# A change to a kernel

A Trainium2 kernel in Tile. Each change is traced through the code before it is run; then its result is given, and at the end why.

## The inputs

From the reference program:

~~~python
D_MODEL = 1024
BATCH = 1
SEQ = 1024
DEPTH = 2
GRID_W = 64
CTX_LEN = 256
W_CONV = D_MODEL
W_LRU = D_MODEL
W_EVEN = W_CONV + W_LRU
N_LRU_HEADS = 8
LRU_HEAD_DIM = W_LRU // N_LRU_HEADS
CONV_WIDTH = 31
CONV_PAD = (15, 15)
SHORT_CONV_WIDTH = 4
SHORT_CONV_PAD = (2, 1)
LRU_C = 8.0
W_POOL = 2 * D_MODEL
POOL_WINDOWS = (2, 4, 8, 16)
N_POOL_GROUPS = len(POOL_WINDOWS)
POOL_GROUP_DIM = W_POOL // N_POOL_GROUPS
N_EVEN = (DEPTH + 1) // 2
N_ODD = DEPTH // 2
RMS_EPS = 1e-6
LN_EPS = 1e-5
kernel_name = "hybrid_conv_rglru_pool_prefix_dit"
_drawn_inputs = setup_inputs
def setup_inputs(seed: int = 0) -> dict:
    key = jax.random.key(seed)
    ks = jax.random.split(key, 32)
    f32 = jnp.float32
    def nrm(k, shape, s):
        return s * jax.random.normal(k, shape, f32)
    ua = jax.random.uniform(ks[20], (N_EVEN, 2, W_LRU), f32, 0.9, 0.999)
    pa = ua ** (1.0 / LRU_C)
    lam = jnp.log(pa) - jnp.log1p(-pa)
    return {
        "x": nrm(ks[0], (BATCH, SEQ, D_MODEL), 1.0),
        "c": nrm(ks[1], (BATCH, D_MODEL), 1.0),
        "ctx": nrm(ks[2], (BATCH, CTX_LEN, D_MODEL), 1.0),
        "c_ctx": nrm(ks[3], (D_MODEL,), 1.0),
        "norm_g": 1.0 + nrm(ks[4], (DEPTH, D_MODEL), 0.1),
        "mod_w": nrm(ks[5], (DEPTH, D_MODEL, 3 * D_MODEL), 0.5 * D_MODEL ** -0.5),
        "mod_b": nrm(ks[6], (DEPTH, 3 * D_MODEL), 0.02),
        "ev_w_in": nrm(ks[7], (N_EVEN, D_MODEL, 3 * W_CONV + 2 * W_LRU), D_MODEL ** -0.5),
        "ev_conv_w": nrm(ks[8], (N_EVEN, CONV_WIDTH, W_CONV), CONV_WIDTH ** -0.5),
        "ev_conv_b": nrm(ks[9], (N_EVEN, W_CONV), 0.02),
        "ev_ln_g": 1.0 + nrm(ks[10], (N_EVEN, W_CONV), 0.1),
        "ev_ln_b": nrm(ks[11], (N_EVEN, W_CONV), 0.02),
        "ev_sconv_w": nrm(ks[12], (N_EVEN, SHORT_CONV_WIDTH, W_LRU), SHORT_CONV_WIDTH ** -0.5),
        "ev_sconv_b": nrm(ks[13], (N_EVEN, W_LRU), 0.02),
        "ev_w_r": nrm(ks[14], (N_EVEN, 2, N_LRU_HEADS, LRU_HEAD_DIM, LRU_HEAD_DIM), LRU_HEAD_DIM ** -0.5),
        "ev_b_r": nrm(ks[15], (N_EVEN, 2, W_LRU), 0.02),
        "ev_w_i": nrm(ks[16], (N_EVEN, 2, N_LRU_HEADS, LRU_HEAD_DIM, LRU_HEAD_DIM), LRU_HEAD_DIM ** -0.5),
        "ev_b_i": nrm(ks[17], (N_EVEN, 2, W_LRU), 0.02),
        "ev_lam": lam,
        "ev_w_out": nrm(ks[18], (N_EVEN, W_EVEN, D_MODEL), W_EVEN ** -0.5),
        "od_w_in": nrm(ks[21], (N_ODD, D_MODEL, 2 * W_POOL), D_MODEL ** -0.5),
        "od_w_grp": nrm(ks[22], (N_ODD, N_POOL_GROUPS, POOL_GROUP_DIM, POOL_GROUP_DIM), POOL_GROUP_DIM ** -0.5),
        "od_scale": 1.0 + nrm(ks[23], (N_ODD, W_POOL), 0.1),
        "od_w_out": nrm(ks[24], (N_ODD, W_POOL, D_MODEL), W_POOL ** -0.5),
        "final_g": 1.0 + nrm(ks[25], (D_MODEL,), 0.1),
    }
def setup_inputs(seed=0):
    import zlib
    import numpy as np
    out = dict(_drawn_inputs(seed))
    spreads = {}
    factors = {'ctx': 9.584,
     'ev_conv_b': 8.0,
     'ev_ln_g': 6.256,
     'ev_ln_b': 32.485,
     'ev_b_r': 51.438,
     'ev_b_i': 25.016,
     'od_scale': 3.492}
    for name, (base, spread) in spreads.items():
        noise = np.random.default_rng([zlib.crc32(name.encode()), seed]).standard_normal(out[name].shape)
        drawn = base * np.exp(spread * noise) if base else spread * noise
        out[name] = __import__('jax').numpy.asarray(drawn.astype(out[name].dtype))
    for name, factor in factors.items():
        out[name] = (out[name] * factor).astype(out[name].dtype)
    return out
~~~

## The kernel

This version passes the check below. Parts that the changes do not touch are left out, as marked.

~~~python
from contextlib import ExitStack
import numpy as np
import concourse.bass as bass
import concourse.tile as tile
from concourse import mybir
from concourse._compat import with_exitstack
F32 = mybir.dt.float32
F32R = mybir.dt.float32r
AF = mybir.ActivationFunctionType
ALU = mybir.AluOpType
PSUM = bass.MemoryType.PSUM
P = 128
S = 1024
C = 256
E = C + S
D = 1024
KT = D // P
H = 512
HALF = (slice(0, H), slice(H, S))
ROW = 64
GROUPS = (1, 3, 2, 0)
WINDOWS = tuple(2 << g for g in GROUPS)
# ... lines 23 to 39 left out
KD = 6
KR = KT - KD
KW = 4 // ((KR + 1) // 2)
BOPS = ("b11", "t1", "t2", "b21", "t3", "b22", "t4")
@with_exitstack
def body(ctx, tc, xT, ctxT, cc, ccol, modT, modW, win, gw, wout, wu, grp, wg, wo1, small, edge, ident, outT):
    nc = tc.nc
    mult, add, sub = ALU.mult, ALU.add, ALU.subtract
    base = ctx.enter_context(tc.tile_pool(name="base", bufs=1))
    dpool = ctx.enter_context(tc.tile_pool(name="dpool", bufs=16))
    xpool = ctx.enter_context(tc.tile_pool(name="xpool", bufs=KT))
    wpool = ctx.enter_context(tc.tile_pool(name="wpool", bufs=2))
    tpool = ctx.enter_context(tc.tile_pool(name="tpool", bufs=4))
    apool = ctx.enter_context(tc.tile_pool(name="apool", bufs=2))
    pm = ctx.enter_context(tc.tile_pool(name="pm", bufs=4, space=PSUM))
# ... lines 55 to 60 stand in the diff
    def dtile(name, dt=F32):
        return dpool.tile([P, S], dt, tag="d", name=name)
    def xtile(name, dt=F32):
        return xpool.tile([P, S], dt, tag="x", name=name)
    def ttile(name):
        return tpool.tile([P, H], F32, tag="t", name=name)
    def atile(name):
        return apool.tile([P, NR * PW], F32, tag="acc", name=name)
    def psum(name):
        return pm.tile([P, H], F32, tag="mm", name=name)
    def wide(name):
        return pc.tile([P, S], F32, tag="xb", name=name)
# ... lines 73 to 77 left out
    def split(src, hi, lo, eng):
        return (nc.scalar.copy(hi, src),
                eng.tensor_tensor(out=lo, in0=src, in1=hi.bitcast(F32), op=sub))
    chain = [None]
    def load(out, src):
        with ExitStack() as lctx:
            if chain[0] is not None:
                lctx.enter_context(tc.issue_after(chain[0].ins))
            d = nc.sync.dma_start(out, src)
            if chain[0] is not None:
                chain[0] = d
    def wload(src, name, eng, n=D, out=None):
        raw = wpool.tile([P, n], F32, tag="wr", name=f"wr_{name}")
        load(raw, src)
        if out is None:
            hi = wpool.tile([P, n], F32R, tag="wh", name=f"wh_{name}")
            lo = wpool.tile([P, n], F32R, tag="wl", name=f"wl_{name}")
        else:
            hi, lo = out(f"wh_{name}", F32R), out(f"wl_{name}", F32R)
        split(raw, hi, lo, eng)
        return hi, lo
    def mm3_steps(ps, w, xs, cols, ks=KT):
        hi, lo = w
        xh, xl = xs
# ... lines 102 to 107 left out
    def mm3(ps, w, xs, cols, ks=KT):
        for _ in mm3_steps(ps, w, xs, cols, ks):
            pass
# ... lines 111 to 148 left out
        ps = psum(f"ms_{name}") if n < H else banks(f"ms_{name}", wn)[0]
# ... lines 150 to 156 left out
        ps, root = banks(f"ms_{name}", wn)
# ... lines 158 to 168 left out
    m0 = base.tile([P, 2, 3 * KT], F32, name="m0")
# ... lines 170 to 173 left out
        for i, vec in enumerate(vecs):
# ... lines 175 to 186 left out
    def fold(g, raw_tile, out_tile, g_tile=None, w_tile=None):
        g_tile = g_tile or dtile
        gh, gl = [], []
        for i in range(2):
            raw = raw_tile(f"graw_{g}_{i}")
            load(raw, grp[g, i])
            th = g_tile(f"gh_{g}_{i}", F32R)
            tl = g_tile(f"gl_{g}_{i}", F32R)
# ... lines 195 to 201 left out
        for kp in range(KT // 2):
            wh, wl = wload(wu[g, kp], f"wu_{g}_{kp}", nc.gpsimd) if w_tile is None else ws[kp]
# ... lines 204 to 242 left out
    hh, hl, ch, cl = [], [], [], []
    with ExitStack() as sctx:
# ... lines 245 to 252 left out
        def raw_tile(name):
            tag = ("wr", "wh", "wl")[raws[0] % 3]
            raws[0] += 1
            return wpool.tile([P, D], F32, tag=tag, name=name)
# ... lines 257 to 265 left out
        def sumsq(acc_, v, n, first, name, eng):
            if first:
                nc.scalar.activation(acc_[:, :n], v, AF.Square)
            else:
                q = ttile(name)
                nc.scalar.activation(q[:, :n], v, AF.Square)
                eng.tensor_tensor(out=acc_[:, :n], in0=acc_[:, :n], in1=q[:, :n], op=add)
        junk = spool.tile([P, D], F32, name="junk")
        def modulation(k):
            for m in (k, KT + k):
                raw = dtile(f"mod0_{m}")
                load(raw, modT[0, m])
                mod_tile(m0, 0, m, raw, (cL, cC), junk)
            mod_scale(m0, a0, 0, k)
        idx = spool.tile([P, P], F32, name="idx")
        ccv = spool.tile([P, KT, 2], F32, name="ccv")
        def mod_row(j):
            ps = psum(f"modr_{j}")[:2, : KR * P]
            for q in range(KT // KW):
                raw = dtile(f"modw_{j}_{q}")
# ... lines 286 to 290 left out
            row = ttile(f"modrow_{j}")[:2, : KR * P]
            nc.scalar.copy(row, ps)
            pst = psum(f"modt_{j}")[:, : 2 * KR].rearrange("p (m c) -> p c m", c=2)
            for e in range(KR):
                nc.tensor.matmul(pst[:, :, e], row[:, e * P : (e + 1) * P], idx[:2, :2], start=True, stop=True)
            ms = slice(j * KT + KD, (j + 1) * KT)
            nc.vector.scalar_tensor_tensor(out=m0[:, :, ms], in0=pst, scalar=1.0 / D,
                                           in1=col(O_MB + ms.start, KR).unsqueeze(1).to_broadcast([P, 2, KR]),
                                           op0=mult, op1=add)
        def modulate(k):
            t = xs[k]
            shift = m0[:, 0, k : k + 1]
            for h in range(2):
                nc.vector.scalar_tensor_tensor(out=t[:, HALF[h]], in0=t[:, HALF[h]], scalar=a0[:, 0, k : k + 1],
# ... lines 305 to 310 stand in the diff
        def modulate_ctx(k):
            i, q4 = k // 4, k % 4
            cs = slice(q4 * C, (q4 + 1) * C)
            nc.gpsimd.tensor_scalar(out=cx[i][:, cs], in0=cx[i][:, cs], scalar1=a0[:, 1, k : k + 1],
                                    scalar2=m0[:, 1, k : k + 1], op0=mult, op1=add)
            ch.append(cth[i][:, cs])
            cl.append(ctl[i][:, cs])
            if q4 == 3:
                split(cx[i], cth[i], ctl[i], nc.gpsimd)
        def x_load(k):
            t = xtile(f"x_{k}")
            load(t, xT[k])
            xs.append(t)
# ... lines 324 to 328 left out
        nc.scalar.activation(ccv, ccv, AF.Silu)
        load(idx, ident)
        for i, t in enumerate((cL, cC)):
# ... lines 332 to 334 left out
            for h in range(2):
                nc.scalar.activation(t[:, HALF[h]], ps[h], AF.Silu, scale=float(D))
# ... lines 337 to 390 left out
    def on(eng, f, *args, **kw):
        with ExitStack() as octx:
            if eng in last:
                octx.enter_context(tc.issue_after(last[eng].ins))
            last[eng] = f(*args, **kw)
        return last[eng]
    def act(*args, **kw):
        return on("act", nc.scalar.activation, *args, **kw)
    def cast(dst, src):
        return on("act", nc.scalar.copy, dst, src)
    def gp(*args, **kw):
        return on("pool", nc.gpsimd.tensor_tensor, *args, **kw)
    def mm3_fixed(ps, w, xs, cols):
        hi, lo = w
        xh, xl = xs
        for k in range(KT):
            kc = slice(k * P, (k + 1) * P)
            on("pe", nc.tensor.matmul, ps, hi[:, kc], xh[k][:, cols], start=(k == 0), stop=False)
            on("pe", nc.tensor.matmul, ps, hi[:, kc], xl[k][:, cols], start=False, stop=False)
            on("pe", nc.tensor.matmul, ps, lo[:, kc], xh[k][:, cols], start=False, stop=(k == KT - 1))
            yield
    def all_of(steps):
        for _ in steps:
            pass
    def raw_load(src, name):
        raw = wpool.tile([P, D], F32, tag="wr", name=f"wr_{name}")
        nc.sync.dma_start(raw, src)
        return raw
    def raw_split(raw, name):
        hi = wpool.tile([P, D], F32R, tag="wh", name=f"wh_{name}")
        lo = wpool.tile([P, D], F32R, tag="wl", name=f"wl_{name}")
        cast(hi, raw)
        gp(out=lo, in0=raw, in1=hi.bitcast(F32), op=sub)
        return hi, lo
    us = []
    NT = 15
    wsum = base.tile([P, KT, NT], F32, name="wsum")
    taps = col(O_CONVW, KT * 31).rearrange("p (j k) -> p j k", k=31)
    nc.vector.tensor_tensor(out=wsum, in0=taps[:, :, 0 : 2 * NT : 2], in1=taps[:, :, 1 : 2 * NT : 2], op=add)
    edges = base.tile([P, KT], F32, name="edges")
# ... lines 431 to 436 stand in the diff
        a, b = max(0, -o), H - max(0, o)
        vec(nc.vector.scalar_tensor_tensor, out=(acc_ if dst is None else dst)[:, a:b], in0=src[:, a + o : b + o],
            scalar=w, in1=acc_[:, a:b], op0=mult, op1=add)
        if dst is not None:
            vec(nc.vector.tensor_copy, out=dst[:, b:], in_=acc_[:, b:])
    def conv(j):
        acc_, late = banks(f"conv{j}", 0)
        ue, uo = us[j][:, 0::2], us[j][:, 1::2]
# ... lines 445 to 448 left out
        vec(nc.vector.tensor_scalar, out=acc_, in0=ue, scalar1=w(15), scalar2=None, op0=mult)
        yield
        vec(nc.vector.tensor_scalar, out=late, in0=uo, scalar1=w(16), scalar2=None, op0=mult)
        yield
        for n in range(NT + 1):
            if n < NT - 1 and n != 7:
                tap(acc_, ue, w(2 * n + 1), n - 7)
                yield
            if n != 8:
                tap(late, uo, w(2 * n), n - 8)
                yield
        if ub is uo:
            edge_sum(j)
            vec(nc.vector.tensor_tensor, out=uo, in0=uo, in1=ue, op=add)
            yield
        tap(acc_, ue, w(2 * NT - 1), NT - 1 - 7, ue)
        yield
        vec(nc.vector.scalar_tensor_tensor, out=acc_, in0=ub, scalar=both(7), in1=ue, op0=mult, op1=sub)
        yield
        vec(nc.vector.scalar_tensor_tensor, out=ue, in0=ue, scalar=bias, in1=late, op0=add, op1=add)
        yield
        vec(nc.vector.scalar_tensor_tensor, out=late[:, : H - 1], in0=ub[:, 1:], scalar=both(8), in1=late[:, 1:],
            op0=mult, op1=sub)
        vec(nc.vector.tensor_copy, out=late[:, H - 1 :], in_=edge_)
        yield
        for i, n in enumerate([n for n in range(NT) if n not in (7, 8)]):
# ... lines 475 to 478 left out
        vec(nc.vector.scalar_tensor_tensor, out=uo, in0=uo, scalar=bias, in1=late, op0=add, op1=add)
# ... lines 480 to 485 left out
    def ln_sums(by=vadd):
        for j in range(summed[0], ended[0]):
            for h in range(2):
                first = us[0][:, HALF[h]] if j == 1 else lnacc[h][:, :H]
                by(out=lnacc[h][:, :H], in0=first, in1=us[j][:, HALF[h]], op=add)
        summed[0] = max(summed[0], ended[0])
    def edge_sum(j):
        vec(nc.vector.scalar_tensor_tensor, out=edge_junk, in0=us[j][:, 1::2][:, H - 8 :], scalar=-1.0,
            in1=taps[:, j, 0:16:2], op0=mult, op1=mult, accum_out=edges[:, j : j + 1])
# ... lines 495 to 497 left out
        vec(nc.vector.tensor_tensor, out=cL[:, HALF[j % 2]], in0=us[j][:, 1::2], in1=us[j][:, 0::2], op=add)
# ... lines 499 to 507 left out
    def fill(n):
        while n > 0:
            try:
                next(going[0])
                n -= 1
            except StopIteration:
                if begun[0] >= whole_[0]:
                    return
                going[0] = conv(begun[0])
                begun[0] += 1
    with ExitStack() as actx:
        upool = actx.enter_context(tc.tile_pool(name="upool", bufs=4, reuse_waits="tile"))
# ... lines 520 to 525 left out
        def other_taps(j, src, dst, between=0):
# ... lines 527 to 549 left out
        def rec_scan(st, d):
            at, iu = st[2][2 * d : 2 * d + 2]
            vec(nc.vector.scalar_tensor_tensor, out=iu, in0=at, scalar=1.0, in1=iu, op0=add, op1=mult)
            if d == 0:
                ctx_, lat = slice(0, C), slice(C, E)
                first = iu[:, C - 1 : C]
            else:
                ctx_, lat = slice(C - 1, None, -1), slice(E - 1, C - 1, -1)
                first = iu[:, 0:1]
# ... lines 559 to 591 left out
        for j in range(KT):
# ... lines 593 to 614 left out
            raw = wpool.tile([P, H], F32, tag="wr", name=f"wr_gw{j}")
# ... lines 616 to 634 left out
            for h in range(2):
# ... lines 636 to 638 left out
                vec(nc.vector.tensor_tensor, out=u[:, HALF[h]], in0=ps, in1=sg[h], op=mult)
            whole_[0] = j + 1
            name = "gb1" if final else f"vg{j + 1}"
            raw = raw_load(win[4 * KT + 1] if final else win[KT + j + 1], name)
            ucn = None
            if not final:
                xc = psum(f"xbc{j + 1}")[:, :C]
                all_of(mm3_fixed(xc, wnext, (ch, cl), slice(0, C)))
                ucn = utile(f"uc{j + 1}")
                first_tap(j + 1, xc, ucn[:, :C])
            fill(3)
# ... lines 650 to 652 left out
            if state is not None:
                for d in range(2):
                    rec_scan(state, d)
                rec_sum(state, gp)
            xb = wide(name if final else f"xb{j + 1}")
            steps = (x for h in range(2) for x in mm3_fixed(xb[:, HALF[h]], wnext, (hh, hl), HALF[h]))
            if state is None:
# ... lines 660 to 665 left out
            for n, _ in enumerate(gate_steps(j, (gwh, gwl), (uh, ul), gates)):
                while done < 16 * (n + 1) // 12:
                    next(steps)
                    done += 1
                if n == 9:
                    w = raw_split(raw, name)
                    rec_input(now, 0)
            all_of(steps)
            fill(19 if state is None else 5 if final else 8)
            state, uc = now, ucn
        gps = {0: [xb[:, h] for h in HALF]}
# ... lines 677 to 684 stand in the diff
                gps[j] = (lambda t: [t[:, h] for h in HALF])(wide(f"gb{j}"))
            else:
                gps[j] = [psum(f"gb{j}_{h}") for h in range(2)]
            for h in range(2):
                all_of(mm3_fixed(gps[j][h], w, (hh, hl), HALF[h]))
        sbs = {}
        def gb_silu(j):
            sbs[j] = [ttile(f"sb{j}_{h}") for h in range(2)]
            for h in range(2):
                act(sbs[j][h], gps[j][h], AF.Silu)
        gb_product(1, w)
        rec_input(state, 1)
        fill(2)
        rec_tanh(state)
        gb_weights(2)
        rec_exp(state)
        gb_product(2, gws[2])
# ... lines 702 to 704 left out
        gb_weights(3)
        gb_silu(0)
        gb_silu(1)
        gb_product(3, gws[3])
        fill(15)
        rec_scan(state, 0)
        raw = raw_load(win[4 * KT + 4], "gb4")
        hi = wpool.tile([P, D], F32R, tag="wh", name="wh_gb4")
        lo = wpool.tile([P, D], F32R, tag="wl", name="wl_gb4")
        cast(hi, raw)
        vec(nc.vector.tensor_tensor, out=lo, in0=raw, in1=hi.bitcast(F32), op=sub)
        gws[4] = hi, lo
        rec_scan(state, 1)
        rec_sum(state, vadd)
        ln_sums()
        at_rest()
    cpool.release()
    vpool = ctx.enter_context(tc.tile_pool(name="vpool", bufs=2, reuse_waits="tile"))
    d2pool = ctx.enter_context(tc.tile_pool(name="d2pool", bufs=16, reuse_waits="tile"))
    def d2tile(name, dt=F32):
        return d2pool.tile([P, S], dt, tag="d2", name=name)
    hpool = ctx.enter_context(tc.tile_pool(name="hpool", bufs=1))
    m1p = hpool.tile([P, 2 * KT, 2], F32, name="m1p")
    cH = hpool.tile([P, H], F32, name="cH")
    def vtile(name):
        return vpool.tile([P, H], F32, tag="v", name=name)
    KH = KT // 2
    def operand(ops, name, alloc, x):
        hi = [alloc(f"{x}_{name}h{i}", F32R) for i in range(2)]
        lo = [alloc(f"{x}_{name}l{i}", F32R) for i in range(2)]
        halves = lambda ts: [t[:, h] for t in ts for h in HALF]
        ops[name] = halves(hi), halves(lo)
    def split_op(ops, name, i, src):
        hi, lo = ops[name]
        return split(src, hi[i], lo[i], nc.vector)
    def block_sums(b11, b12, b21, b22, t3, eng):
        eng.tensor_tensor(out=t3, in0=b22, in1=b12, op=sub)
        eng.tensor_tensor(out=b12, in0=b12, in1=b11, op=sub)
        eng.tensor_tensor(out=b11, in0=b22, in1=b12, op=sub)
        eng.tensor_tensor(out=b21, in0=b21, in1=b11, op=sub)
        return dict(t2=b11, t1=b12, t3=t3, t4=b21, b22=b22)
    loaded = [None]
    def wquad_begin(src, name, ring):
        raw = []
        for i in range(2):
            r = wpool.tile([P, D], F32, tag="wr", name=f"wr_{name}_{i}")
            loaded[0] = nc.sync.dma_start(r, src[i])
            raw.append(r)
        a11, a12 = [raw[0][:, h] for h in HALF]
        a21, a22 = [raw[1][:, h] for h in HALF]
        def op(v, i):
            t = ring(f"wq_{name}_{i}")
            split(v, t[:, HALF[0]], t[:, HALF[1]], nc.vector)
            return t
        s3 = ttile(f"ws_{name}")
        nc.vector.tensor_tensor(out=s3, in0=a11, in1=a21, op=sub)
        nc.vector.tensor_tensor(out=a21, in0=a21, in1=a22, op=add)
        p1, p5 = op(a11, 1), op(a21, 5)
        nc.vector.tensor_tensor(out=a11, in0=a21, in1=a11, op=sub)
        def rest():
            p6, p2, p7 = op(a11, 6), op(a12, 2), op(s3, 7)
            nc.vector.tensor_tensor(out=a12, in0=a12, in1=a11, op=sub)
            p3 = op(a12, 3)
            return p1, p2, p3, op(a22, 4), p5, p6, p7
        return rest
    def wquad(src, name, ring, late=False):
        raw = []
        for i in range(2):
            r = wpool.tile([P, D], F32, tag="wr", name=f"wr_{name}_{i}")
            loaded[0] = nc.sync.dma_start(r, src[i])
            raw.append(r)
        a11, a12 = [raw[0][:, h] for h in HALF]
        a21, a22 = [raw[1][:, h] for h in HALF]
        def op(v, i):
            t = ring(f"wq_{name}_{i}")
            split(v, t[:, HALF[0]], t[:, HALF[1]], nc.vector)
            return t
# ... lines 782 to 800 left out
    def prod(ps, w, op, first, last):
        xh, xl = op
        for k in range(KH):
            hi, lo = w[:, k * P : (k + 1) * P], w[:, H + k * P : H + (k + 1) * P]
            nc.tensor.matmul(ps, hi, xh[k], start=(first and k == 0), stop=False,
                             skip_group_check=not first)
            nc.tensor.matmul(ps, hi, xl[k], start=False, stop=False, skip_group_check=not first)
            mm = nc.tensor.matmul(ps, lo, xh[k], start=False, stop=(k == KH - 1),
                                  skip_group_check=not first)
        return mm
    def quad(w, name, ops, put, ahead=None):
        p1, p2, p3, p4, p5, p6, p7 = w
        a, c, b = psum(f"qa_{name}"), psum(f"qc_{name}"), psum(f"qb_{name}")
        prod(a, p1, ops["b11"], True, False)
        with tc.high_priority(offset=EVAC):
            evac = nc.scalar.copy(b, a)
        prod(c, p5, ops["t1"], True, False)
        with tc.high_priority(offset=EVAC):
            put(1, 1, c, 0)
        prod(b, p6, ops["t2"], False, False)
        with tc.high_priority(offset=EVAC):
            put(0, 1, b, 0)
        prod(a, p2, ops["b21"], False, True)
# ... lines 824 to 826 left out
        if ahead is not None:
            with tc.issue_after(evac.ins):
                w = ahead()
        prod(b, p7, ops["t3"], False, False)
        with tc.high_priority(offset=EVAC):
            put(1, 1, b, 1)
        prod(c, p3, ops["b22"], False, True)
        with tc.high_priority(offset=EVAC):
            put(0, 1, c, 1)
        prod(b, p4, ops["t4"], False, True)
        with tc.high_priority(offset=EVAC):
            put(1, 0, b, None)
        return w
    def keep_part(parts, name, i, x):
        parts[i] = ttile(f"s{i}_{name}")
# ... lines 842 to 877 stand in the diff
        t = vtile(f"xp{m}_{h}")
        nc.sync.dma_start(t, xT[m][:, HALF[h]])
        gp(out=t, in0=t, in1=v, op=add)
        nc.sync.dma_start(x1_part[m][:, HALF[h]], t)
    lnmu, lnsq = {}, {}
    def ln_mean(h):
        lnmu[h], lnsq[h] = banks(f"mu{h}", h)
        on("pe", nc.tensor.matmul, lnmu[h], ones, lnacc[h][:, :H], start=True, stop=True)
    lsq = {}
    def ln_square(j, h):
        v = us[j][:, HALF[h]]
        vec(nc.vector.tensor_tensor, out=v, in0=v, in1=lnmu[h], op=sub)
        if j == 0:
            act(lnsq[h], v, AF.Square)
        else:
            lsq[j, h] = ttile(f"lsq{j}_{h}")
            act(lsq[j, h], v, AF.Square)
    def ln_add(j, h):
        if j > 0:
            vec(nc.vector.tensor_tensor, out=lnacc[h][:, :H] if j == KT - 1 else lnsq[h],
                in0=lnsq[h], in1=lsq.pop((j, h)), op=add)
    lnrt, lnr = {}, {}
    def ln_root(h):
        ps, lnr[h] = banks(f"ms_ln{h}", h)
        on("pe", nc.tensor.matmul, ps, ones, lnacc[h][:, :H], start=True, stop=True)
        lnrt[h] = ttile(f"sq_ln{h}")
        act(lnrt[h], ps, AF.Sqrt, bias=eps_l)
    def ln_scale(h):
        vec(nc.vector.reciprocal, out=lnr[h], in_=lnrt[h])
        for j in range(KT):
            v = us[j][:, HALF[h]]
            vec(nc.vector.tensor_tensor, out=v, in0=v, in1=lnr[h], op=mult)
# ... lines 910 to 970 stand in the diff
            load_c(0, cH, HALF[q])
            for k in range(KT):
                for n in (k, KT + k):
                    raw = ttile(f"mod1_{n}_{q}")
                    nc.sync.dma_start(raw, modT[1, n, :, HALF[q]])
                    nc.vector.scalar_tensor_tensor(out=raw, in0=raw, scalar=1.0, in1=cH, op0=mult, op1=mult,
                                                   accum_out=m1p[:, n, q : q + 1])
                    if q:
                        nc.vector.scalar_tensor_tensor(out=m1[:, 0, n : n + 1], in0=m1p[:, n, 0:1],
                                                       scalar=m1p[:, n, 1:2], in1=col(O_MB + 3 * KT + n),
                                                       op0=add, op1=add)
                if q:
                    mod_scale(m1, a1, 1, k)
                yield
    mods = mod_halves()
    ring_n = 0
    def ring_w(name):
        nonlocal ring_n
        tag = ("wh", "wl", "d", "d")[ring_n % 4]
        ring_n += 1
# ... lines 991 to 1009 stand in the diff
        split_op(ya, "b21", i, b21)
        t1, t2, t3, t4 = b11, ttile(f"yat2_{i}"), b12, b21
        nc.vector.tensor_tensor(out=t1, in0=b12, in1=b11, op=sub)
        nc.vector.tensor_tensor(out=t3, in0=b22, in1=b12, op=sub)
        nc.vector.tensor_tensor(out=t2, in0=b22, in1=t1, op=sub)
        nc.vector.tensor_tensor(out=t4, in0=b21, in1=t2, op=sub)
        split_op(ya, "t2", i, t2)
# ... lines 1017 to 1029 stand in the diff
    nacc = [atile("n1acc0"), atile("n1acc1")]
    def square_acc(acc_, v, first, name):
        if first:
            nc.scalar.activation(acc_, v, AF.Square)
        else:
            q = ttile(name)[:, : v.shape[-1]]
            nc.scalar.activation(q, v, AF.Square)
            nc.vector.tensor_tensor(out=acc_, in0=acc_, in1=q, op=add)
    def woa(m, w, ahead):
        for q in range(2):
            x1[m + q] = xtile(f"x1_{m + q}")
        def put(i, h, x, part):
            v, dr = x1[m + i][:, HALF[h]], x1_part[m + i][:, HALF[h]]
            if part != 1:
                nc.sync.dma_start(v, dr)
            nc.vector.scalar_tensor_tensor(out=v, in0=x, scalar=m0[:, 0, 2 * KT + m + i : 2 * KT + m + i + 1],
                                           in1=v, op0=mult, op1=add)
            if part != 0:
# ... lines 1048 to 1059 stand in the diff
    for f in (fold2, fold2, fold3, fold3):
        next(f)
    for f in (fold2, fold3):
        for _ in f:
            pass
    def ring_x(name):
        return xpool.tile([P, S], F32R, tag="x", name=name)
    first_ring = iter(["wh", "wl", "wh", "wl"])
    def ring_first(name):
        tag = next(first_ring, None)
        return dtile(name, F32R) if tag is None else wpool.tile([P, D], F32R, tag=tag, name=name)
# ... lines 1071 to 1073 left out
    def split_x(name, i, src, shift, eng):
        hi, lo = bx[name]
        if shift is None:
            split(src, hi[i], lo[i], eng)
        else:
            nc.scalar.activation(hi[i], src, AF.Identity, bias=shift)
            nc.vector.scalar_tensor_tensor(out=lo[i], in0=src, scalar=shift, in1=hi[i].bitcast(F32), op0=add, op1=sub)
# ... lines 1081 to 1086 left out
    for name in ("b11", "b21"):
        operand(bx, name, dtile, "x")
    for name in ("t2", "t1", "t3", "b22"):
        operand(bx, name, d2tile, "x")
    operand(bx, "t4", dtile, "x")
    for i in range(KH):
        split_x("b11", i, scaled(0, i), shift(i), None)
    wv0 = v_weights(0, ring_first)
    for i in range(KH):
        b11, b21 = x1[i][:, HALF[0]], scaled(0, KH + i)
        split_x("b21", i, b21, shift(KH + i), None)
        b12, b22 = scaled(1, i), scaled(1, KH + i)
# ... lines 1099 to 1107 left out
    def pool(m, h, vp):
# ... lines 1109 to 1112 left out
        while ww < win_:
# ... lines 1114 to 1123 left out
            step, end = a_, b_
# ... lines 1125 to 1147 left out
    def y_keep(m):
        b11, b12, b21, b22 = y_blocks(m)
# ... lines 1150 to 1155 left out
    def y_operand(ops, part, name, raw_tile, alloc):
        hi, lo = [], []
# ... lines 1158 to 1167 left out
        halves = lambda ts: [t[:, h] for t in ts for h in HALF]
# ... lines 1169 to 1173 left out
                      alloc or (dtile if name in ("b11", "b21", "t4") else d2tile))
    def wo_ring(tags):
        def ring(name):
# ... lines 1177 to 1181 left out
            return wpool.tile([P, D], F32R, tag=tag, name=name)
# ... lines 1183 to 1192 left out
                vp = wpool.tile([P, D], F32, tag=("wh", "wl")[i % 2], name=f"vp{i}")[:, : NR * PW]
# ... lines 1194 to 1249 left out
    def square_fin(m, h, cols, v):
        first = fin[h] is None
# ... lines 1252 to 1256 left out
    def gated(k, v, x):
        return nc.vector.scalar_tensor_tensor(out=v, in0=x, scalar=m1[:, 0, 2 * KT + k : 2 * KT + k + 1],
                                              in1=v, op0=mult, op1=add)
# ... lines 1260 to 1317 left out
    def prod_cols(ps, wp, op, first, last, cols):
        xh, xl = op
        return prod(ps[:, cols], wp, ([v[:, cols] for v in xh], [v[:, cols] for v in xl]), first, last)
    after = [None]
# ... lines 1322 to 1369 left out
    def last_half0(m, w, ahead=None):
# ... lines 1371 to 1393 left out
        with tc.high_priority(offset=EVAC):
            gated(m + 1, y0, b)
            fin_add(HALF[0], square(m + 1, HALF[0]))
            vec = gated(m + 1, y1, b)
# ... lines 1398 to 1400 left out
    wb, _, _ = last_half0(m, wa, ahead)
    _, mm, after[0] = last_half0(m + 2, wb)
    nc.scalar.activation(dsh[:, 0:1], fin[0][:, 0:1], AF.Sqrt)
    fps = [banks(f"fin_ms{h}", h) for h in range(2)]
    first, second = slice(H, H + H // 2), slice(H + H // 2, S)
# ... lines 1406 to 1442 left out
    for _ in out0:
# ... lines 1444 to 1446 left out
        for _ in fin_out(cols, *root):
            pass
def layout(i):
# ... lines 1450 to 1453 left out
    def vec(v):
        v = np.asarray(v)
        return v.reshape(-1, P).T
# ... lines 1457 to 1475 left out
    wout = np.stack([cols(w_out[:D]), cols(w_out[D:])], axis=1)
    od_out = od_out.reshape(2, KT // 2, 2, P, D).transpose(0, 2, 1, 3, 4).reshape(2, D, D)
    wo1 = np.stack([cols(od_out[0]), cols(od_out[1])], axis=1)
    small = np.concatenate([
        conv_w.reshape(31, KT, P).transpose(2, 1, 0).reshape(P, KT * 31),
        vec(i["ev_conv_b"]), vec(i["ev_ln_g"]), vec(i["ev_ln_b"]),
        sconv_w.reshape(4, KT, P).transpose(2, 1, 0).reshape(P, KT * 4),
        vec(i["ev_sconv_b"]), vec(i["ev_b_r"]), vec(i["ev_b_i"]), vec(i["ev_lam"]),
        vec(i["norm_g"]), vec(i["mod_b"]), vec(groups(np.asarray(i["od_scale"]).reshape(2 * D), 0)), vec(i["final_g"]),
    ], axis=1)
    edge = np.ones((4, 16), np.float32)
    for g, w in enumerate(WINDOWS):
# ... lines 1488 to 1493 left out
    return {
        "xT": f(x.T.reshape(KT, P, S)),
# ... lines 1496 to 1501 left out
        "win": f(cols(w_in)),
        "gw": f(gates),
        "wout": f(wout),
        "wu": f(wu),
        "grp": f(grp),
        "wg": f(cols(od_in[:, 2 * D :])),
        "wo1": f(wo1),
        "small": f(small),
        "edge": f(edge),
        "ident": np.eye(P, dtype=np.float32) * np.float32(D),
    }
def kernel(**inputs):
    import concourse.bacc as bacc
    from concourse.bass_utils import run_bass_kernel_spmd
    nc = bacc.Bacc("TRN2", target_bir_lowering=False, num_devices=1)
    arrays, args = layout(inputs), []
    for name, a in arrays.items():
        args.append(nc.dram_tensor(name, a.shape, mybir.dt.from_np(a.dtype), kind="ExternalInput").ap())
    args.append(nc.dram_tensor("outT", (KT, P, S), F32, kind="ExternalOutput").ap())
    with tile.TileContext(nc, schedule_with_timeline_sim=True) as tc:
        body(tc, *args)
    r = run_bass_kernel_spmd(nc, [arrays], core_ids=[0])
    out = np.asarray(r.results[0]["outT"])
    return np.ascontiguousarray(out.reshape(D, S).T).reshape(1, S, D)
~~~

## The check

Each version is built for the chip and then run in the instruction-level simulator with its race detector on. The run must end, and the outputs must be finite and agree with the reference within bounds. A version can fail by a data race, a semaphore race, a deadlock, NaN or inf, wrong values, a read of memory that it has not written, or a refusal by the build. The simulator fills memory that was never written with NaN and refuses most reads of bytes that still belong to an earlier tile. Tile gives a tile its slot at its first write; tiles of one tag take their slots in the order in which the code first writes them, while other ready work may be reordered; a deadlock over slots is found when the kernel is built.

## Change 1, to the kernel above

~~~diff
--- before.py
+++ after.py
@@ -55,6 +55,8 @@
     pc = ctx.enter_context(tc.tile_pool(name="pc", bufs=1, space=PSUM))
     dram = ctx.enter_context(tc.tile_pool(name="dram", bufs=1, space=bass.MemoryType.DRAM))
     wfold = [dram.tile([4, P, KT, P], F32, tag=f"wfold{g}", name=f"wfold{g}") for g in range(4)]
+    h_raw = [dram.tile([P, S], F32, tag=f"h_raw{k}", name=f"h_raw{k}") for k in range(KT)]
+    ga_raw = [dram.tile([P, S], F32, tag=f"ga_raw{j}", name=f"ga_raw{j}") for j in range(KT)]
     yb_raw = [dram.tile([P, S], F32, tag=f"yb_raw{j}", name=f"yb_raw{j}") for j in range(KT)]
     y_raw = [{n: dram.tile([P, 2 * S], F32, tag=f"y_{n}_{p}", name=f"y_{n}_{p}") for n in BOPS} for p in range(2)]
     x1_part = [dram.tile([P, S], F32, tag=f"x1_part{j}", name=f"x1_part{j}") for j in range(KT)]
@@ -305,6 +307,7 @@
                                                in1=rx[h], op0=mult, op1=mult)
             th, tl = dtile(f"h0h_{k}", F32R), dtile(f"h0l_{k}", F32R)
             nc.scalar.activation(th, t, AF.Identity, bias=shift)
+            nc.scalar.dma_start(h_raw[k], t)
             nc.vector.scalar_tensor_tensor(out=tl, in0=t, scalar=shift, in1=th.bitcast(F32), op0=add, op1=sub)
             hh.append(th)
             hl.append(tl)
@@ -431,6 +434,8 @@
     edge_junk = base.tile([P, 8], F32, name="edge_junk")
     lnacc = [atile("lnsum0"), atile("lnsum1")]
     fixed = [True]
+    dsh0 = base.tile([P, KT // 2], F32, name="dsh0")
+    nc.vector.tensor_tensor(out=dsh0, in0=m0[:, 0, KT // 2 : KT], in1=m0[:, 0, : KT // 2], op=sub)
     def vec(f, **kw):
         return on("vec", f, **kw) if fixed[0] else f(**kw)
     def tap(acc_, src, w, o, dst=None):
@@ -677,8 +682,7 @@
         gws = {}
         def gb_weights(j):
             src, name = ((win[4 * KT + j], f"gb{j}") if j < KT else
-                         (wout[j - KT, 1], f"wob{j - KT}") if j < 2 * KT else
-                         (win[2 * KT + (0, KT // 2)[j - 2 * KT]], f"ga{(0, KT // 2)[j - 2 * KT]}"))
+                         (wout[j - KT, 1], f"wob{j - KT}"))
             gws[j] = raw_split(raw_load(src, name), name)
         def gb_product(j, w):
             if j == 4:
@@ -842,36 +846,182 @@
         nc.scalar.copy(parts[i], x)
     def wr_tile(name):
         return wpool.tile([P, D], F32, tag="wr", name=name)
-    bh, bl = [], []
     def gated(n, between):
-        th, tl = d2tile(f"ybh{n}", F32R), d2tile(f"ybl{n}", F32R)
         for h in range(2):
             y = vtile(f"yr{n}_{h}")
             nc.sync.dma_start(y, yb_raw[n][:, HALF[h]])
             vec(nc.vector.tensor_tensor, out=y, in0=y, in1=sbs[n][h], op=mult)
-            cast(th[:, HALF[h]], y)
-            fill(1)
-            vec(nc.vector.tensor_tensor, out=tl[:, HALF[h]], in0=y, in1=th[:, HALF[h]].bitcast(F32), op=sub)
+            nc.sync.dma_start(yb_raw[n][:, HALF[h]], y)
             fill(between)
-        bh.append(th)
-        bl.append(tl)
+    hth, htl, hraw = [], [], []
+    def block_load(i):
+        hraw.append([(d2tile if i < KH - 1 else wr_tile)(f"hraw{i}_{r}") for r in range(2)])
+        for r in range(2):
+            nc.sync.dma_start(hraw[i][r], h_raw[i + r * KH])
+    def block_sum(i):
+        (b11, b12), (b21, b22) = [[t[:, h] for h in HALF] for t in hraw[i]]
+        stt = nc.vector.scalar_tensor_tensor
+        vec(stt, out=b22, in0=b22, scalar=dsh0[:, i : i + 1], in1=b12, op0=add, op1=sub)
+        vec(nc.vector.tensor_tensor, out=b12, in0=b12, in1=b11, op=sub)
+        vec(stt, out=b11, in0=b11, scalar=m0[:, 0, i : i + 1], in1=b22, op0=add, op1=add)
+        vec(stt, out=b21, in0=b21, scalar=m0[:, 0, KH + i : KH + i + 1], in1=b11, op0=add, op1=sub)
+        hth.append([d2tile(f"hth{i}_{r}", F32R) for r in range(2)])
+        for r in range(2):
+            cast(hth[i][r], hraw[i][r])
+    def block_split(i):
+        htl.append([d2tile(f"htl{i}_{r}", F32R) for r in range(2)])
+        for r in range(2):
+            vec(nc.vector.tensor_tensor, out=htl[i][r], in0=hraw[i][r], in1=hth[i][r].bitcast(F32), op=sub)
+    tags = iter(("wh", "wl") * 64)
+    def quad_weights(src, name):
+        raw = []
+        for i in range(2):
+            raw.append(wpool.tile([P, D], F32, tag="wr", name=f"wr_{name}_{i}"))
+            nc.sync.dma_start(raw[i], src[i])
+        a11, a12 = [raw[0][:, h] for h in HALF]
+        a21, a22 = [raw[1][:, h] for h in HALF]
+        def op(v, i):
+            t = wpool.tile([P, D], F32R, tag=next(tags), name=f"wq_{name}_{i}")
+            cast(t[:, HALF[0]], v)
+            gp(out=t[:, HALF[1]], in0=v, in1=t[:, HALF[0]].bitcast(F32), op=sub)
+            return t
+        yield op(a11, 1)
+        gp(out=a21, in0=a21, in1=a22, op=add)
+        yield op(a21, 5)
+        gp(out=a11, in0=a21, in1=a11, op=sub)
+        yield op(a11, 6)
+        yield op(a12, 2)
+        gp(out=a21, in0=a22, in1=a11, op=sub)
+        yield op(a21, 7)
+        gp(out=a12, in0=a12, in1=a11, op=sub)
+        yield op(a12, 3)
+        yield op(a22, 4)
+    QUADS = [("gb", KT - 2)] + [("ga", m) for m in range(0, KT, 2)]
+    stream = (w for what, m in QUADS
+              for w in quad_weights([win[(4 if what == "gb" else 2) * KT + m + i] for i in range(2)], f"{what}{m}q"))
+    ready = []
+    def pull(n=1):
+        for _ in range(n):
+            w = next(stream, None)
+            if w is not None:
+                ready.append(w)
+    def prod_fixed(ps, op, first):
+        w, (xh, xl) = ready.pop(0), hops[op]
+        for k in range(KH):
+            hi, lo = w[:, k * P : (k + 1) * P], w[:, H + k * P : H + (k + 1) * P]
+            for n, (a, x) in enumerate(((hi, xh[k]), (hi, xl[k]), (lo, xh[k]))):
+                on("pe", nc.tensor.matmul, ps, a, x, start=(first and k + n == 0), stop=(k == KH - 1 and n == 2),
+                   skip_group_check=not first)
+    late = []
+    def quad_fixed(name, keep, between, step=None):
+        a, c, b = psum(f"qa_{name}"), psum(f"qc_{name}"), psum(f"qb_{name}")
+        s = [None, None]
+        def out(i, h, x, t=None):
+            t = ttile(f"o{i}{h}_{name}") if t is None else t
+            act(t, x, AF.Silu)
+            keep(i, h, t)
+        def total(i, x):
+            t = vtile(f"cp{i}_{name}")
+            cast(t, x)
+            vec(nc.vector.tensor_tensor, out=s[i], in0=s[i], in1=t, op=add)
+            late.append(lambda: out(i, 1, s[i], s[i]))
+        for n, (ps, op, first) in enumerate(((a, "b11", True), (c, "t1", True), (b, "t2", False), (a, "b21", False),
+                                             (b, "t3", False), (c, "b22", False), (b, "t4", False))):
+            prod_fixed(ps, op, first)
+            if n == 0:
+                cast(b, a)
+            elif n in (1, 2):
+                if late:
+                    late.pop(0)()
+                s[2 - n] = ttile(f"s{2 - n}_{name}")
+                cast(s[2 - n], ps)
+            elif n in (4, 5):
+                total(5 - n, ps)
+            else:
+                out(n // 6, 0, ps)
+            pull()
+            if step is not None:
+                step(n)
+            fill(between)
+    bh, bl = [], []
+    def gated_load(n):
+        alloc = dtile if n < KH else d2tile
+        bl.append(alloc(f"ybl{n}", F32R))
+        nc.sync.dma_start(bl[n].bitcast(F32), yb_raw[n])
+    def gated_split(n):
+        bh.append((dtile if n < KH else d2tile)(f"ybh{n}", F32R))
+        raw = bl[n].bitcast(F32)
+        cast(bh[n], raw)
+        args = dict(out=bl[n], in0=raw, in1=bh[n].bitcast(F32), op=sub)
+        if n % 2:
+            vec(nc.vector.tensor_tensor, **args)
+        else:
+            gp(**args)
     gb_product(4, gws[4])
+    block_load(0)
     gated(0, 1)
     gb_silu(2)
     gb_weights(5)
+    block_load(1)
+    block_sum(0)
+    gated(1, 0)
+    gb_silu(3)
+    block_split(0)
+    block_load(2)
+    block_sum(1)
     gb_product(5, gws[5])
-    gated(1, 1)
-    for j in range(3, KT + 1):
-        if j < KT:
-            gb_silu(j)
-        if 3 < j < KT - 1:
-            gb_weights(j + 2)
-        if 3 < j < KT - 2:
-            gb_product(j + 2, gws[j + 2])
-        gated(j - 1, (0, 0, 2, 2, 2, 2, 1, 0)[j - 1])
-        if j == KT - 1:
-            gb_weights(j + 2)
+    gated(2, 0)
+    block_split(1)
+    block_load(3)
+    block_sum(2)
+    pull(2)
+    gb_silu(4)
+    gated(3, 0)
+    block_split(2)
+    block_sum(3)
+    pull(2)
+    block_split(3)
+    ln_sums()
+    halves = lambda ts, h: [t[:, HALF[h]] for t in ts]
+    hops = {"b11": (halves(hh[:KH], 0), halves(hl[:KH], 0)), "b21": (halves(hh[KH:], 0), halves(hl[KH:], 0)),
+            "b22": (halves(hh[KH:], 1), halves(hl[KH:], 1))}
+    for name, r, h in (("t1", 0, 1), ("t2", 0, 0), ("t3", 1, 1), ("t4", 1, 0)):
+        hops[name] = tuple(halves([t[r] for t in ts], h) for ts in (hth, htl))
+    def keep_sb(i, h, t):
+        sbs.setdefault(KT - 2 + i, [None, None])[h] = t
+    def first_step(n):
+        if n == 0:
+            gb_silu(5)
+        if n in (0, 3):
+            gated(4 + n // 3, 1)
+    quad_fixed("gb6", keep_sb, 2, first_step)
+    def keep_ga(m):
+        def keep(i, h, t):
+            nc.sync.dma_start(ga_raw[m + i][:, HALF[h]], t)
+        return keep
+    def second_step(n):
+        if n == 2:
+            for q in (KT - 2, KT - 1):
+                gated(q, 0)
+    def last_step(n):
+        if n == 0:
+            for q in range(KH):
+                gated_load(q)
+        if n > 1:
+            for q in ((0,), (1,), (2, 3), (4,), (5,))[n - 2]:
+                gated_split(q)
+        if n in (1, 2):
+            for q in (2 * n + 2, 2 * n + 3):
+                gated_load(q)
+        if n > 4:
+            gb_weights(KT + n - 5)
+    for m in range(0, KT, 2):
+        quad_fixed(f"ga{m}", keep_ga(m), 4, second_step if m == 0 else last_step if m == KT - 2 else None)
         ln_sums()
+    gated_split(6)
+    gated_split(7)
+    while late:
+        late.pop(0)()
     def wob_evict(m, h):
         v = ttile(f"wo_{m}_{h}")
         act(v, wob_ps[m][h], AF.Identity, scale=m0[:, 0, 2 * KT + m : 2 * KT + m + 1])
@@ -910,61 +1060,52 @@
     def ln_silu(j, h):
         v = us[j][:, HALF[h]]
         act(v, v, AF.Silu, bias=col(O_L4 + j), scale=col(O_LNG + j))
+    def ga_mult(j, h):
+        t = ttile(f"gat{j}_{h}")
+        nc.sync.dma_start(t, ga_raw[j][:, HALF[h]])
+        v = us[j][:, HALF[h]]
+        vec(nc.vector.tensor_tensor, out=v, in0=v, in1=t, op=mult)
     wob_ps = {}
+    MEAN = 1
     for m in range(KT):
         w = gws[KT + m]
         wob_ps[m] = [psum(f"wob{m}_{h}") for h in range(2)]
         steps = [mm3_fixed(wob_ps[m][h], w, (bh, bl), HALF[h]) for h in range(2)]
         if m == 0:
-            for h in range(2):
-                for _ in range(KT - 1):
+            for _ in range(KT - 1):
+                for h in range(2):
                     next(steps[h])
         for h in range(2):
             all_of(steps[h])
-            if m == KT - 2:
+            if m == MEAN + 1:
                 for j in range(KT):
                     ln_square(j, h)
                     if h and j < 2:
                         ln_add(KT - 2 + j, 0)
                     elif j > 1:
                         ln_add(j - 2, h)
-            elif m == KT - 1:
+            elif m == MEAN + 2:
                 for j in (KT - 2, KT - 1) if h == 0 else ():
                     ln_add(j, 1)
                 ln_root(h)
             wob_evict(m, h)
-            fill(7)
-            ln_sums()
-        gb_weights(KT + m + 2)
-        if m == KT - 3:
+            if m <= MEAN:
+                fill(7)
+                ln_sums()
+        if m < KT - 2:
+            gb_weights(KT + m + 2)
+        if m == MEAN:
             while ended[0] < KT:
                 fill(1)
             ln_sums()
             for h in range(2):
                 ln_mean(h)
-    gaps = {}
-    def ga_product(j, w, h):
-        gaps[j, h] = psum(f"ga{j}_{h}")
-        all_of(mm3_fixed(gaps[j, h], w, (hh, hl), HALF[h]))
-    def ga_silu(j, h):
-        act(gaps[j, h], gaps[j, h], AF.Silu)
-    def ga_evict(j, h):
-        v = us[j][:, HALF[h]]
-        vec(nc.vector.tensor_tensor, out=v, in0=v, in1=gaps[j, h], op=mult)
-    for n, j in enumerate((0, KH)):
-        for h in range(2):
-            ga_product(j, gws[2 * KT + n], h)
-    for h in range(2):
-        ln_scale(h)
-        for j in (0, KH, 1, KH + 1, 2, KH + 2, 3, KH + 3):
-            ln_silu(j, h)
-        if h == 0:
-            ga_silu(0, 0)
-    for j, h in ((0, 1), (KH, 0), (KH, 1)):
-        ga_silu(j, h)
-    for j in (0, KH):
-        for h in range(2):
-            ga_evict(j, h)
+        elif m > MEAN + 2 and m - MEAN - 3 < 2:
+            h = m - MEAN - 3
+            ln_scale(h)
+            for i in range(KH):
+                for j in (i, KH + i):
+                    ln_silu(j, h)
     fixed[0] = False
     def mod_halves():
         for q in range(2):
@@ -991,19 +1132,14 @@
         return dtile(name, F32R) if tag == "d" else wpool.tile([P, D], F32R, tag=tag, name=name)
     ya = {}
     for name in BOPS[:4]:
-        operand(ya, name, d2tile, "ya")
+        operand(ya, name, dtile if name[0] == "b" else d2tile, "ya")
     kept = {name: [] for name in BOPS[4:]}
     for i in range(KH):
-        for j in (i, KH + i) if i else ():
-            w = wload(win[2 * KT + j], f"ga{j}", nc.gpsimd)
-            if j == KT - 1:
-                w0 = wquad_begin([wout[q, 0] for q in range(2)], "woa0", ring_w)
-            for h in range(2):
-                ps = psum(f"ga{j}_{h}")
-                mm3(ps, w, (hh, hl), HALF[h])
-                nc.scalar.activation(ps, ps, AF.Silu)
-                v = us[j][:, HALF[h]]
-                nc.vector.tensor_tensor(out=v, in0=v, in1=ps, op=mult)
+        if i == KH - 1:
+            w0 = wquad_begin([wout[q, 0] for q in range(2)], "woa0", ring_w)
+        for h in range(2):
+            for j in (i, KH + i):
+                ga_mult(j, h)
         b11, b12 = [us[i][:, h] for h in HALF]
         b21, b22 = [us[KH + i][:, h] for h in HALF]
         split_op(ya, "b11", i, b11)
@@ -1017,13 +1153,11 @@
         split_op(ya, "t1", i, t1)
         for name, v in zip(BOPS[4:], (t3, b22, t4)):
             kept[name].append(v)
-        for _ in range((6, 6, 4, 0)[i]):
-            next(mods)
     def wo_weights(m):
         return wquad([wout[m + i, 0] for i in range(2)], f"woa{m}", ring_w)
     w0 = w0()
     for name in BOPS[4:]:
-        operand(ya, name, dtile, "ya")
+        operand(ya, name, dtile if name == "t3" else d2tile, "ya")
         for i in range(KH):
             split_op(ya, name, i, kept[name][i])
     x1 = [None] * KT
@@ -1048,12 +1182,14 @@
                 nc.sync.dma_start(dr, v)
                 square_acc(nacc[h][:, :H], v, (m, i) == (0, h), f"n1q{m}_{i}_{h}")
         return quad(w, f"woa{m}", ya, put, ahead)
-    idD = cH[:, :P]
-    nc.sync.dma_start(idD, ident)
     fold2 = fold(2, wr_tile, vtile, d2tile, [None, None, dtile, dtile])
     fold3 = fold(3, wr_tile, vtile, d2tile, [dtile] * 4)
     for m in range(0, KT, 2):
         w0 = woa(m, w0, (lambda: wo_weights(m + 2)) if m < KT - 2 else None)
+        for _ in range(4):
+            next(mods)
+    idD = cH[:, :P]
+    nc.sync.dma_start(idD, ident)
     dsh = hpool.tile([P, KH], F32, name="dsh")
     nc.vector.tensor_tensor(out=dsh, in0=m1[:, 0, KH:KT], in1=m1[:, 0, 0:KH], op=sub)
     rs = [rstd_cols(nacc[h][:, :H], f"n1{h}", idD, hpool, h) for h in range(2)]
~~~

### Trace

**Step 1. The diff, hunk by hunk.**
- DRAM: `h_raw` and `ga_raw`, eight [128,1024] tiles each.
- `modulate`: `nc.scalar.dma_start(h_raw[k], t)`, tag "x" as source.
- `dsh0` [128,4] in `base`, subtracting shift columns.
- `gb_weights` loses its "ga" source.
- Main hunk: `gated` now writes back to `yb_raw`. New are `block_load/sum/split` (d2 and wr), `quad_weights` (wr, wh, wl), `quad_fixed` (tags mm, t, v), and `gated_load/split` (d, d2).
- wob loop: LN work moves to `MEAN`; the ga products are removed.
- `ya` loop: operands change pools, `ga_mult` reads `ga_raw`, and `mods` moves into the woa loop. The `idD` load moves after it.

**Step 2. Is the unshifted copy of h used with the right shifts?** `t` is stored before the shift is added. `block_sum` computes:
- b22 := b22 + (s_hi − s_lo) − b12, which is t3;
- b12 := b12 − b11, which is t1, where the shift cancels;
- b11 := b11 + s_lo + t3, which is t2;
- b21 := b21 + s_hi − t2, which is t4.

`hops` picks t1 at (row 0, half 1), t2 at (0,0), t3 at (1,1) and t4 at (1,0). These are exactly the places written.

**Step 3. Do the weights come out in the order consumed?** `quad_weights` yields 1, 5, 6, 2, 7, 3, 4. For 7, a22 − (a21+a22−a11) = a11−a21, equal to `s3` in `wquad_begin`. `quad_fixed` consumes b11, t1, t2, b21, t3, b22, t4, as in `quad`. The sums are s[1] = c + b after t3, and s[0] = b after t2 plus c after b22. Both agree with the `put` calls of `quad`. The algebra holds.

**Step 4. PSUM bits for `b`.** `cast(b, a)` seeds b from ScalarE, and the next matmuls have start False. The Trainium skill's PSUM page says that an engine write leaves the bits alone, so the seed is added to only where an earlier matmul left them set. The products just before, such as gb3 and gb5, write all 512 columns of their "mm" banks, and so do the quads themselves. No narrow `start=True` write into "mm" is printed between them.

**Step 5. Tag "t", four slots, across gb6 and ga0.** In gb6 at n=3, sb5 (two tiles), s1 and s0 are live when `o00` wants a slot. Can the slot come free? `gated(5)` frees sb5 and is VectorE work that needs the earlier Silu, and it does not wait for `o00`.

In ga0 at n=1, the four live tiles are o00, s0, s1 and o10 of gb6. `gated(6)` with h=0 reads only o00, so it can run and give up a slot. At n=2 the Silu of s0 precedes the new cast on ScalarE, and h=1 frees s0. `gated(7)` frees the rest. Each wait is met by work that does not follow the waiter.

**Step 6. Tag "d2", 16 slots.** hraw0, hraw1 and hraw2 use it in passing. hth and htl add up to 8 + 8 = 16. After `block_split(1)` the live tiles are hth0, htl0, hth1, htl1 and hraw2, that is 8 + 2 = 10. hth2 gives 12, and htl2 gives 14, then 12 once hraw2 ends. hth3 makes 14 and htl3 makes 16. It just fits.

**Step 7. Tag "wr", two slots.** With KH = 4, `(d2tile if i < KH - 1 else wr_tile)` sends i = 3 to `wr_tile`. Both hraw3_0 and hraw3_1 therefore take "wr" in `wpool`, whose `bufs=2`. The code order is:

1. `block_load(3)`: DMAs write hraw3_0 and hraw3_1.
2. `block_sum(2)`.
3. `pull(2)`.
4. `gb_silu(4)`, `gated(3, 0)`, `block_split(2)`.
5. `block_sum(3)`: vector sums, then `cast(hth[3][r], hraw[3][r])`.
6. `pull(2)`.
7. `block_split(3)`: the last readers of hraw3.

The first `pull` enters `quad_weights`. It makes `wr_gb6q_0` and `wr_gb6q_1`, both tag "wr", and starts their DMAs. It then runs `op(a11, 1)`, whose `cast(t[:, HALF[0]], v)` reads `wr_gb6q_0`.

Could these take slots before hraw3? Tiles of one tag are first written in code order, and hraw3's DMAs stand earlier. Both slots then belong to hraw3, so `wr_gb6q_0` waits until an hraw3 tile is released. That needs the cast of item 5 and the subtraction in item 7.

**Step 8. Can item 5 run ahead of item 3?** `cast` is `on("act", nc.scalar.copy, dst, src)`, and `on` enters `tc.issue_after(last[eng].ins)`. Every fixed ScalarE instruction is thus ordered behind the previous one. The cast of `wq_gb6q_1` comes before `gb_silu(4)`, which comes before the casts of hth3. Unlike step 5, the work that would free the slot is behind the waiter on the same engine's chain.

The cycle is:
- the cast in `op(a11, 1)` waits for the data of `wr_gb6q_0`;
- that DMA waits for a "wr" slot held by hraw3_0 or hraw3_1;
- the slot's release waits for `cast(hth[3][r], …)` and for `block_split(3)`, whose subtraction also reads hth3;
- `cast(hth[3][r], …)` is ordered after the first cast.

Is there another path out? `fixed[0]` does not matter, because `cast` always goes through `on`. There is no third "wr" slot. Releasing only one hraw3 tile still requires a cast later in the chain. The cycle exists on every schedule.

**Step 9. Remaining places, briefly.** `gated` stores to `yb_raw` and `gated_load` reads it later; both are Tile DRAM tiles, so the dependency is tracked. `ga_raw` halves are written by `keep_ga` for every m and both halves. The last two come from the `while late` loop, before `ga_mult` reads. `gated_load` writes `bl[n]` through an F32 bitcast, then `gated_split` subtracts in place, element for element. In `woa`, `mods` advances four per trip, 16 in all, which equals 2 × 8 yields.

**Step 10. Weighing.** The arithmetic, "t" slots, "d2" slots and DRAM traffic close. The "wr" cycle does not depend on timing and would be met when the schedule is built, before any value is computed. The forecast is a deadlock over slots: the first `pull(2)` stands between `block_load(3)` and `block_sum(3)` while hraw3 holds both "wr" slots.

Verdict before the run: it deadlocks (chance of passing: 5 in 100).

### Result

The version deadlocked.

~~~text
DeadlockException: Deadlock detected!
Tile ybl0_4610 (needed by I-4611, InstDMACopy from kernel.py::950) is waiting for a slot of tag 'd' of pool 'dpool' (bufs=16); all of that tag's slots are held by h0h_0_489, h0h_1_518, h0h_2_525, h0h_3_532, h0h_4_539, h0h_5_546, h0h_6_553, h0h_7_560, h0l_0_490, h0l_1_519, h0l_2_526, h0l_3_533, h0l_4_540, h0l_5_547, h0l_6_554, h0l_7_561.
Tile wr_gb6q_0_3854 (needed by I-3855, InstDMACopy from kernel.py::880) is waiting for a slot of tag 'wr' of pool 'wpool' (bufs=2); all of that tag's slots are held by hraw3_0_3842, hraw3_1_3843.
Tile yr5_0_3998 (needed by I-3999, InstDMACopy from kernel.py::852) is waiting for a slot of tag 'v' of pool 'vpool' (bufs=2); all of that tag's slots are held by yr4_0_3926, yr4_1_3931.
If the tiles on a line above must be live at the same time, raise bufs= for their tag or give some of them another tag.
  line 1657, in kernel: with tile.TileContext(nc, schedule_with_timeline_sim=True) as tc:
~~~

## Trying a fix

Steps 7 and 8 found it: `wr_gb6q_0` lacks a "wr" slot, both held by `hraw3_0` and `hraw3_1`. The `ybl0` and `yr5_0` lines are consequences. The first `pull(2)` set it off; all four weight pulls belong after `block_split(3)`, the last reader of both holders.

~~~diff
--- before.py
+++ after.py
@@ -975,11 +975,10 @@
     block_load(3)
     block_sum(2)
-    pull(2)
     gb_silu(4)
     gated(3, 0)
     block_split(2)
     block_sum(3)
-    pull(2)
     block_split(3)
+    pull(4)
     ln_sums()
     halves = lambda ts, h: [t[:, HALF[h]] for t in ts]
~~~

The casts of `hth3` and the subtractions that free both "wr" slots now precede every cast of `wr_gb6q_0`. Four pulled tiles fill exactly two "wh" and two "wl" slots, which the gb4 and gb5 products release earlier. Consumption order is unchanged. At ga6, eight freed "d" slots take eight tiles, and eight "d2" slots likewise. Hidden convolution lines and PSUM bits seeding `b` remain the main risks. Chance of passing: 80 in 100.

The patched version passed the check.

The pass confirms that the slot cycle was the only fault the check could reach, so the `ybl0` and `yr5_0` lines did follow from it; the patched version was not run on a chip. The patch cures the fault. It gives up the early pulls beside `gated(3, 0)` and `block_split(2)`. By the code, moving the second `pull(2)` past `block_split(3)` looks unneeded, since those subtractions are VectorE work; no run tested that alone.

## Why change 1 failed

Two rules decide the case. A tile gets its slot at its first write, in code order within a tag, and the slot comes back only after the tile's last use, here its last reader; the check states the first part, and the message shows both slots still held. `on` with `tc.issue_after` keeps the ScalarE work that goes through it in code order; that is in the code. Before the change, "wr" held only raw weights in this stretch, and their own `raw_split` stood ahead of the next request.

On a chip. The build stops while the instructions are being ordered, so no program exists and nothing reaches a chip.

The trace in hindsight. Steps 7 and 8 decided it, and the message bears them out. The patched version keeps the lines behind steps 2 and 3 (the algebra), the 16 `mods` advances and the DRAM traffic, so its pass supports them. It also keeps four "t" slots and 16 "d2" slots, so steps 5 and 6 are borne out as counts that suffice in that order. Step 4 speaks only of printed writes into "mm", so it rests partly on left-out lines; the pass agrees with it.

To carry over. When a change borrows a small tag for long-lived tiles, list every later request for that tag before their last reader. Then check whether that reader, or any work it needs, must come after work that waits for the request, be it through data, another slot or a forced order on an engine. Here the last reader is a VectorE subtraction, and it is the ScalarE cast it needs that stands behind.
